# A change to a kernel

A Trainium2 kernel in Tile. Each change is traced through the code before it is run; then its result is given, and at the end why.

## The inputs

From the reference program:

~~~python
D_MODEL = 2048
BATCH = 1
SEQ = 256
DEPTH = 1
PLE_DIM = 256
ATTN_HEADS = 8
ATTN_HEAD_DIM = 128
ATTN_BLOCK = 128
MLSTM_HEADS = 4
MLSTM_QK_DIM = 128
MLSTM_V_DIM = 256
MLSTM_CHUNK = 64
CONV_WIDTH = 4
ATTN_WIDTH = ATTN_HEADS * ATTN_HEAD_DIM
MLSTM_QK_WIDTH = MLSTM_HEADS * MLSTM_QK_DIM
MLSTM_WIDTH = MLSTM_HEADS * MLSTM_V_DIM
MIX_WIDTH = ATTN_WIDTH + MLSTM_WIDTH
D_FF = -(-8 * D_MODEL // (3 * 256)) * 256
IN_WIDTHS = (ATTN_WIDTH, ATTN_WIDTH, ATTN_WIDTH, ATTN_HEADS,
             MLSTM_QK_WIDTH, MLSTM_QK_WIDTH, MLSTM_WIDTH, MLSTM_HEADS, MLSTM_HEADS, MLSTM_WIDTH)
IN_COLS = sum(IN_WIDTHS)
EPS = 1e-6
kernel_name = 'fox_mlstm_parallel_hybrid_block'
_first_inputs = setup_inputs
_narrow_inputs = setup_inputs
~~~

The reference program's inputs, by name, type and shape:

~~~text
x: float32 [1, 256, 2048]
p: float32 [1, 1, 256, 256]
w_norm_mix: float32 [1, 2048]
w_in: float32 [1, 2048, 6160]
fox_f_bias: float32 [1, 8]
q_norm_w: float32 [1, 128]
k_norm_w: float32 [1, 128]
mlstm_conv_w: float32 [1, 4, 1024]
mlstm_conv_b: float32 [1, 1024]
mlstm_i_bias: float32 [1, 4]
mlstm_f_bias: float32 [1, 4]
mlstm_out_norm_w: float32 [1, 1024]
w_out: float32 [1, 2048, 2048]
w_norm_ffn: float32 [1, 2048]
w_ffn_gate: float32 [1, 2048, 5632]
w_ffn_up: float32 [1, 2048, 5632]
w_ffn_down: float32 [1, 5632, 2048]
w_norm_ple: float32 [1, 2048]
w_ple_gate: float32 [1, 2048, 2048]
w_ple_proj: float32 [1, 256, 2048]
w_ple_post_norm: float32 [1, 2048]
~~~

## The kernel

This version passes the check below.

~~~python
from contextlib import ExitStack, contextmanager
import concourse.bass as bass
import concourse.tile as tile
from concourse import mybir
from concourse.masks import make_identity
F32 = mybir.dt.float32
F32R = mybir.dt.float32r
BF16 = mybir.dt.bfloat16
I32 = mybir.dt.int32
AF = mybir.ActivationFunctionType
ALU = mybir.AluOpType
AX = mybir.AxisListType
P = 128
EPS = 1e-6
NEG = -1e30
def block_kernel(ctx, tc, x, p, w_norm_mix, w_in, fox_f_bias, q_norm_w, k_norm_w, conv_w, conv_b,
                 i_bias, f_bias, out_norm_w, w_out, w_norm_ffn, w_gate, w_up, w_down, w_norm_ple,
                 w_ple_gate, w_ple_proj, w_ple_post, out):
    nc = tc.nc
    x, p, out = x[0], p[0, 0], out[0]
    w_in, w_out, w_gate, w_up, w_down = w_in[0], w_out[0], w_gate[0], w_up[0], w_down[0]
    w_ple_gate, w_ple_proj = w_ple_gate[0], w_ple_proj[0]
    D = x.shape[1]
    DFF = w_gate.shape[1]
    KD = D // P
    const = ctx.enter_context(tc.tile_pool(name="const", bufs=1))
    res = ctx.enter_context(tc.tile_pool(name="res", bufs=1))
    act = ctx.enter_context(tc.tile_pool(name="act", bufs=8))
    wpool = ctx.enter_context(tc.tile_pool(name="wpool", bufs=4))
    quads = ctx.enter_context(tc.tile_pool(name="quads", bufs=2))
    small = ctx.enter_context(tc.tile_pool(name="small", bufs=2))
    ps = ctx.enter_context(tc.tile_pool(name="ps", bufs=2, space=bass.MemoryType.PSUM))
    ident = const.tile([P, P], F32, name="ident")
    make_identity(nc, ident)
    rows_a = const.tile([16, P], F32, name="rows_a")
    nc.sync.dma_start(out=rows_a, in_=w_norm_mix[0].rearrange("(a c) -> a c", c=P))
    warm = const.tile([P, 1], F32, name="warm")
    nc.vector.memset(warm, 0.0)
    nc.scalar.activation(warm, warm, AF.Copy)
    xres = res.tile([P, 2, D], F32, name="xres")
    x_v = x.rearrange("(b p) k -> p b k", p=P)
    def load_x(c0, c1):
        nc.sync.dma_start(out=xres[:, :, c0:c1], in_=x_v[:, :, c0:c1])
    rows_b = const.tile([82, P], F32, name="rows_b")
    def load_rows_b():
        r0 = 0
        for src in (w_norm_ffn[0], w_norm_ple[0], out_norm_w[0], conv_w[0].rearrange("t c -> (t c)"), conv_b[0],
                    q_norm_w[0], k_norm_w[0]):
            nr = src.shape[0] // P
            nc.sync.dma_start(out=rows_b[r0:r0 + nr, :], in_=src.rearrange("(a c) -> a c", c=P))
            r0 += nr
        for c0, src in ((0, fox_f_bias[0]), (8, f_bias[0]), (12, i_bias[0])):
            nc.sync.dma_start(out=gb[:, c0:c0 + src.shape[0]], in_=src.partition_broadcast(P))
    gb = const.tile([P, 16], F32, name="gb")
    vec_a = const.tile([P, 16], F32, name="vec_a")
    vec_b = const.tile([P, 82], F32, name="vec_b")
    def load_vec(rows, vec, n):
        t = ps.tile([P, 512], F32, name="tr")
        nc.tensor.transpose(t[:, 0:n], rows, ident[0:n, 0:n])
        nc.vector.tensor_copy(vec, t[:, 0:n])
    v_ffn, v_ple, v_on, v_cw, v_cb = 0, 16, 32, 40, 72
    v_q, v_k = 80, 81
    @contextmanager
    def in_order(engines):
        traced = nc.cur_bb.bb.instructions
        start = len(traced)
        yield
        last = {}
        for ins in list(traced[start:]):
            if ins.engine in engines:
                if ins.engine in last:
                    tc.add_manual_dep(ins, last[ins.engine].name,
                                      mybir.DependencyInfo(mybir.DependencyClass.NoSync, mybir.DependencyReason.DATA),
                                      reason="in_order")
                last[ins.engine] = ins
    def rsqrt(y, ss, scale, shape):
        v = small.tile(shape, F32, name="rs_v")
        t = small.tile(shape, F32, name="rs_t")
        nc.vector.tensor_scalar(v, ss, scale, EPS, ALU.mult, ALU.add)
        nc.vector.tensor_scalar(t.bitcast(I32), v.bitcast(I32), 1, None, ALU.logical_shift_right)
        nc.vector.tensor_scalar(y.bitcast(I32), t.bitcast(I32), -1, 0x5f3759df, ALU.mult, ALU.add)
        for _ in range(3):
            nc.vector.tensor_tensor(t, y, y, op=ALU.mult)
            nc.vector.scalar_tensor_tensor(t, v, -0.5, t, op0=ALU.mult, op1=ALU.mult)
            nc.vector.scalar_tensor_tensor(y, t, 1.5, y, op0=ALU.add, op1=ALU.mult)
    def sumsq(dst, src):
        sq = small.tile([P, 512], BF16, name="sq")
        n = src.shape[-1]
        nc.scalar.activation(sq[:, 0:n], src, AF.Square, accum_out=dst)
    def new_act():
        return (act.tile([P, 4, 256], F32R, name="act_h"), act.tile([P, 4, 256], F32R, name="act_l"))
    def split(dst, k, nk, src, scale=None):
        hi, lo = dst[0][:, k:k + nk, :], dst[1][:, k:k + nk, :]
        if scale is None:
            nc.scalar.copy(hi, src)
            nc.vector.tensor_tensor(lo, src, hi.bitcast(F32), op=ALU.subtract)
        else:
            nc.scalar.activation(hi, src, AF.Copy, scale=scale)
            nc.vector.scalar_tensor_tensor(lo, src, scale, hi.bitcast(F32), op0=ALU.mult, op1=ALU.subtract)
    bg = []
    class Task:
        def __init__(self, steps, after=()):
            self.steps, self.after, self.done = steps, after, False
            bg.append(self)
        def step(self):
            if next(self.steps, bg) is bg:
                self.done = True
                bg.remove(self)
    def advance(count):
        for t in [t for t in bg if all(a.done for a in t.after)][:count]:
            t.step()
    made_by = {}
    def transpose_pair(srcs):
        t = ps.tile([P, 2, 256], F32, name="tr")
        for j in range(2):
            for b in range(2):
                nc.tensor.transpose(t[:, j, b * P:(b + 1) * P], srcs(b, j), ident)
        return t
    def transpose_in(dst, srcs, k0, scales):
        n = len(scales)
        for j0 in range(0, n, 2):
            if j0:
                yield
            t = transpose_pair(lambda b, j: srcs(b, j0 + j))
            if scales[j0] is None:
                split(dst, k0 + j0, 2, t)
            else:
                for j in range(2):
                    split(dst, k0 + j0 + j, 1, t[:, j:j + 1, :], scales[j0 + j])
    def block_transpose(dst, srcs):
        for b in range(2):
            src = srcs(b).rearrange("p (k c) -> p k c", c=P)
            for i in range(4):
                yield
                for j in range(4):
                    nc.vector.transpose(dst[32 * j:32 * j + 32, :, b * P + 32 * i:b * P + 32 * i + 32],
                                        src[32 * i:32 * i + 32, :, 32 * j:32 * j + 32])
    def scratch():
        return quads.tile([P, 4, 256], F32, name="quad")
    def split_by_blocks(dst, tmp, srcs, scales):
        yield from block_transpose(tmp, srcs)
        for k in range(0, 4, 2):
            yield
            if scales[k] is None:
                split(dst, k, 2, tmp[:, k:k + 2, :])
            else:
                for j in (k, k + 1):
                    split(dst, j, 1, tmp[:, j:j + 1, :], scales[j])
    def linear(w, acts, c0, n, pieces=None, before=None, load=None, width=2):
        po = [ps.tile([P, 512], F32, name=f"acc{b}") for b in range(2)]
        total = w.shape[0] // P
        if pieces is None:
            step = 1024 // n if n < 512 else 2
            pieces = [(k, min(step, total - k)) for k in range(0, total, step)]
        count = 0
        for kt, nk in pieces:
            if before is None:
                advance(width)
            def piece(name, dt):
                return wpool.tile([P, 1024], dt, name=name)[:, 0:nk * n].rearrange("p (k n) -> p k n", k=nk)
            if load is not None:
                load(kt)
            wr = piece("wr", F32)
            nc.sync.dma_start(out=wr, in_=w[kt * P:(kt + nk) * P, c0:c0 + n].rearrange("(k p) n -> p k n", p=P))
            wh, wl = piece("wh", F32R), piece("wl", F32R)
            nc.scalar.copy(wh, wr)
            nc.vector.tensor_tensor(wl, wr, wh.bitcast(F32), op=ALU.subtract)
            if before is not None:
                before(kt, nk)
            for j in range(nk):
                ah, al = acts[(kt + j) // 4]
                while id(ah) in made_by and not made_by[id(ah)].done:
                    advance(2)
                kk = (kt + j) % 4
                count += 1
                for b in range(2):
                    s = slice(b * P, (b + 1) * P)
                    nc.tensor.matmul(po[b][:, 0:n], ah[:, kk, s], wh[:, j, :], start=count == 1, stop=False)
                    nc.tensor.matmul(po[b][:, 0:n], ah[:, kk, s], wl[:, j, :], start=False, stop=False)
                    nc.tensor.matmul(po[b][:, 0:n], al[:, kk, s], wh[:, j, :], start=False, stop=count == total)
        return [t[:, 0:n] for t in po]
    with tc.tile_pool(name="mixp", bufs=1) as mp:
        acts_x = [new_act() for _ in range(4)]
        qs_w = const.tile([P, 1], F32, name="qs_w")
        ss_x = const.tile([P, 2, 4], F32, name="ss_x")
        rstd1 = const.tile([P, 2], F32, name="rstd1")
        x_cols = {0: 0, 1: 256, **{k: 256 + k * 128 for k in range(2, KD - 2, 2)}}
        def x_cols_at(kt):
            if kt in x_cols:
                load_x(x_cols[kt], x_cols[kt] + 256)
        x_pairs = iter(range(0, KD, 2))
        def x_pair():
            k = next(x_pairs, None)
            if k is not None:
                for _ in transpose_in(acts_x[k // 4], lambda b, j: xres[:, b, (k + j) * P:(k + j + 1) * P], k % 4,
                                      [vec_a[:, k + j:k + j + 1] for j in range(2)]):
                    pass
        def x_piece(kt, nk):
            if kt != 1:
                x_pair()
        def x_stats():
            for c in range(4):
                for b in range(2):
                    sumsq(ss_x[:, b, c:c + 1], xres[:, b, c * 512:(c + 1) * 512])
            ssr = small.tile([P, 2], F32, name="ssr")
            nc.vector.tensor_reduce(ssr, ss_x, axis=AX.X, op=ALU.add)
            rsqrt(rstd1, ssr, 1.0 / D, [P, 2])
        tasks = {}
        def params():
            load_rows_b()
            yield
            yield
            load_vec(rows_b, vec_b, 82)
            nc.vector.tensor_scalar(qs_w, vec_b[:, v_q:v_q + 1], float(P) ** -0.5, None, ALU.mult)
        def quad(name, bufs):
            return mp.tile([P, 4, 256], F32, name=name, bufs=bufs)
        def qk_norm(s, dT, vec):
            ss = small.tile([P, 2, 4], F32, name="ss_qk")
            rr = small.tile([P, 2, 4], F32, name="r_qk")
            for b in range(2):
                for h in range(4):
                    sumsq(ss[:, b, h:h + 1], s[:, b, h * P:(h + 1) * P])
                yield
            rsqrt(rr, ss, 1.0 / P, [P, 2, 4])
            for b in range(2):
                yield
                sv = s[:, b, :].rearrange("p (h d) -> p h d", d=P)
                nc.vector.tensor_tensor(sv, sv, rr[:, b, :].unsqueeze(2).broadcast_to([P, 4, P]), op=ALU.mult)
            for k in range(0, 4, 2):
                yield
                t = transpose_pair(lambda b, j: s[:, b, (k + j) * P:(k + j + 1) * P])
                nc.scalar.activation(dT[:, k:k + 2, :], t, AF.Copy, scale=vec)
        def qk_proj(c0, which, before=None):
            first = [(0, 1), (1, 1)] + [(k, 2) for k in range(2, KD, 2)]
            if before is None:
                po = linear(w_in, acts_x, c0, 512)
            else:
                with in_order((mybir.EngineType.Activation, mybir.EngineType.DVE)):
                    load_vec(rows_a, vec_a, 16)
                    po = linear(w_in, acts_x, c0, 512, before=before, load=x_cols_at, pieces=first)
                    x_stats()
                tasks["params"] = Task(params())
            s = quad("qs", 2).rearrange("p (b k) t -> p b (k t)", b=2)
            for b in range(2):
                nc.scalar.activation(s[:, b, :], po[b], AF.Copy, scale=rstd1[:, b:b + 1])
            dT = quad("qkT", 4)
            return dT, Task(qk_norm(s, dT, qs_w if which == "q" else vec_b[:, v_k:v_k + 1]), [tasks["params"]])
        q0 = qk_proj(0, "q", x_piece)
        k0 = qk_proj(1024, "k")
        sA = mp.tile([P, 2, 1032], F32, name="m8", bufs=3)
        sB = mp.tile([P, 2, 1032], F32, name="sB")
        for c in range(3):
            po = linear(w_in, acts_x, 3072 + c * 344, 344)
            for b in range(2):
                nc.scalar.activation(sA[:, b, c * 344:(c + 1) * 344], po[b], AF.Copy, scale=rstd1[:, b:b + 1])
        u = mp.tile([P, 8, 259], F32, name="m8", bufs=3)
        cv = mp.tile([P, 8, 256], F32, name="m8", bufs=3)
        nc.gpsimd.memset(u[:, :, 0:3], 0.0)
        def conv(j0):
            t = transpose_pair(lambda b, j: sA[:, b, 8 + (j0 + j) * P:8 + (j0 + j + 1) * P])
            nc.scalar.copy(u[:, j0:j0 + 2, 3:259], t)
            for ch in (j0, j0 + 1):
                for tap in range(4):
                    yield
                    if tap == 0:
                        nc.vector.tensor_scalar(cv[:, ch, :], u[:, ch, 0:256], vec_b[:, v_cw + ch:v_cw + ch + 1],
                                                vec_b[:, v_cb + ch:v_cb + ch + 1], ALU.mult, ALU.add)
                    else:
                        k = v_cw + tap * 8 + ch
                        nc.vector.scalar_tensor_tensor(cv[:, ch, :], u[:, ch, tap:tap + 256], vec_b[:, k:k + 1],
                                                       cv[:, ch, :], op0=ALU.mult, op1=ALU.add)
            yield
            nc.scalar.activation(u[:, j0:j0 + 2, 0:256], cv[:, j0:j0 + 2, :], AF.Sigmoid)
            yield
            nc.vector.scalar_tensor_tensor(cv[:, j0:j0 + 2, :], u[:, j0:j0 + 2, 0:256],
                                           float(P) ** -0.5 if j0 < 4 else 1.0, cv[:, j0:j0 + 2, :],
                                           op0=ALU.mult, op1=ALU.mult)
        convs = [Task(conv(j0), [tasks["params"]]) for j0 in range(0, 8, 2)]
        for c in range(3):
            po = linear(w_in, acts_x, 4104 + c * 344, 344)
            for b in range(2):
                nc.scalar.activation(sB[:, b, c * 344:(c + 1) * 344], po[b], AF.Copy, scale=rstd1[:, b:b + 1])
        ones = mp.tile([P, P], F32, name="ones")
        Ut = mp.tile([P, P], F32, name="Ut")
        Uc = mp.tile([P, P], F32, name="Uc")
        Un = mp.tile([P, P], F32, name="Un")
        Ch = mp.tile([P, P], F32, name="Ch")
        sel = mp.tile([44, 12], F32R, name="sel")
        identb = mp.tile([P, P], BF16, name="identb")
        maskb = mp.tile([P, P], BF16, name="maskb")
        nc.gpsimd.memset(ones, 1.0)
        nc.gpsimd.affine_select(out=Ut, in_=ones, compare_op=ALU.is_ge, fill=0.0, base=0, pattern=[[1, P]],
                                channel_multiplier=-1)
        nc.gpsimd.memset(Ch, -1.0)
        nc.gpsimd.affine_select(out=Ch, in_=Ch, compare_op=ALU.is_ge, fill=0.0, base=63, pattern=[[0, P]],
                                channel_multiplier=-1)
        nc.gpsimd.tensor_tensor(out=Uc, in0=Ut, in1=Ch, op=ALU.add)
        nc.gpsimd.tensor_tensor(out=Un, in0=Ut, in1=ones, op=ALU.subtract)
        nc.gpsimd.memset(maskb, 0.0)
        nc.gpsimd.affine_select(out=maskb, in_=maskb, compare_op=ALU.is_ge, fill=NEG, base=0, pattern=[[-1, P]],
                                channel_multiplier=1)
        make_identity(nc, identb)
        sel0 = mp.tile([44, 12], F32, name="sel0")
        nc.gpsimd.memset(sel0, 0.0)
        for base in (0, -32):
            nc.gpsimd.affine_select(out=sel0, in_=sel0, compare_op=ALU.not_equal, fill=1.0, base=base,
                                    pattern=[[-1, 12]], channel_multiplier=1)
        nc.gpsimd.tensor_copy(sel, sel0)
        z, iz, za, zs, zt, nl = (mp.tile([P, 2, 12], F32, name=n) for n in ("z", "iz", "za", "zs", "zt", "nl"))
        R = mp.tile([44, 384], F32R, name="R")
        ncT = mp.tile([P, 2, 4], F32, name="ncT")
        nBT = mp.tile([P, 2, 4], F32, name="nBT")
        nc.gpsimd.memset(iz, 0.0)
        nc.gpsimd.memset(R.bitcast(F32), 0.0)
        def gates():
            for b in range(2):
                nc.vector.tensor_tensor(z[:, b, 0:8], sA[:, b, 0:8], gb[:, 0:8], op=ALU.add)
                nc.vector.tensor_tensor(z[:, b, 8:12], sB[:, b, 1028:1032], gb[:, 8:12], op=ALU.add)
                nc.vector.tensor_tensor(iz[:, b, 8:12], sB[:, b, 1024:1028], gb[:, 12:16], op=ALU.add)
            nc.vector.scalar_tensor_tensor(za, z, -1.0, z, op0=ALU.mult, op1=ALU.max)
            nc.scalar.activation(za, za, AF.Exp, scale=-1.0)
            yield
            nc.vector.tensor_scalar(zt, za, 2.0, None, ALU.add)
            nc.vector.reciprocal(zt, zt)
            nc.vector.tensor_tensor(zs, za, zt, op=ALU.mult)
            nc.vector.tensor_tensor(za, zs, zs, op=ALU.mult)
            nc.vector.tensor_scalar(zt, za, 1.0 / 15, None, ALU.mult)
            yield
            for d in (13, 11, 9, 7, 5, 3):
                nc.vector.scalar_tensor_tensor(zt, zt, 1.0 / d, za, op0=ALU.add, op1=ALU.mult)
            nc.vector.scalar_tensor_tensor(zs, zt, 1.0, zs, op0=ALU.add, op1=ALU.mult)
            nc.vector.tensor_scalar(zt, z, -1.0, 0.0, ALU.mult, ALU.max)
            nc.vector.scalar_tensor_tensor(nl, zs, 2.0, zt, op0=ALU.mult, op1=ALU.add)
            yield
            pr = ps.tile([P, 512], F32, name="tr")
            for c0, terms in ((0, ((nl, 0, Uc), (iz, 0, ident))),
                              (128, ((nl, 0, Un), (nl, 1, Ch), (iz, 0, ident))),
                              (256, ((nl, 1, Uc), (iz, 1, ident)))):
                for i, (a, b, m) in enumerate(terms):
                    nc.tensor.matmul(pr[0:12, c0:c0 + P], a[:, b, :], m, start=i == 0, stop=i == len(terms) - 1)
            nc.scalar.copy(R[0:12, :], pr[0:12, 0:384])
            nc.vector.tensor_tensor(R[32:44, :], pr[0:12, 0:384], R[0:12, :].bitcast(F32), op=ALU.subtract)
            yield
            pt = ps.tile([P, 512], F32, name="tr")
            for b in range(2):
                nc.tensor.matmul(pt[:, b * 4:b * 4 + 4], Uc, nl[:, b, 8:12], start=True, stop=True)
            nc.tensor.matmul(pt[:, 8:12], Ut, nl[:, 0, 8:12], start=True, stop=True)
            nc.tensor.matmul(pt[:, 12:16], ones, nl[:, 0, 8:12], start=True, stop=False)
            nc.tensor.matmul(pt[:, 12:16], Ut, nl[:, 1, 8:12], start=False, stop=True)
            nc.vector.tensor_copy(ncT, pt[:, 0:8].rearrange("p (b h) -> p b h", b=2))
            nc.vector.tensor_copy(nBT, pt[:, 8:16].rearrange("p (b h) -> p b h", b=2))
        gates_done = Task(gates())
        NK = (P, 2 * P)
        def bias_mms(t, b, h, start):
            r0 = 0 if b == 0 else 128
            nc.tensor.matmul(t[:, b, 0:NK[b]], sel[:, h:h + 1].broadcast_to([44, P]), R[:, r0:r0 + NK[b]], start=start, stop=False)
            nc.tensor.matmul(t[:, b, b * P:(b + 1) * P], identb, maskb, start=False, stop=True)
        def transpose_probs(src):
            t = ps.tile([P, 512], F32, name="tr")
            nc.tensor.transpose(t[:, 0:128], src[:, 0, 0:P], ident)
            nc.tensor.transpose(t[:, 128:256], src[:, 1, 0:P], ident)
            nc.tensor.transpose(t[:, 256:384], src[:, 1, P:2 * P], ident)
            d = mp.tile([P, 384], F32, name="probT", bufs=2)
            nc.scalar.copy(d, t[:, 0:384])
            return d
        ssh = mp.tile([P, 2, 4], F32, name="ssh")
        rh = mp.tile([P, 2, 4], F32, name="rh")
        def mlstm(h):
            pD = ps.tile([P, 2, 256], F32, name="sc")
            for b in range(2):
                bias_mms(pD, b, 8 + h, True)
            pS = ps.tile([P, 2, 256], F32, name="sc")
            for b in range(2):
                nc.tensor.matmul(pS[:, b, 0:NK[b]], cv[:, h, b * P:(b + 1) * P], cv[:, 4 + h, 0:NK[b]], start=True, stop=True)
            mx = small.tile([P, 2], F32, name="mx")
            eb = small.tile([P, 2], F32, name="eb")
            em = small.tile([P, 2], F32, name="em")
            den = small.tile([P, 2], F32, name="den")
            for b in range(2):
                nc.vector.tensor_reduce(mx[:, b:b + 1], pD[:, b, 0:NK[b]], axis=AX.X, op=ALU.max)
            nc.vector.tensor_tensor(mx, mx, ncT[:, :, h], op=ALU.subtract)
            nc.vector.scalar_tensor_tensor(mx, nBT[:, :, h], -1.0, mx, op0=ALU.mult, op1=ALU.max)
            nc.vector.scalar_tensor_tensor(eb, ncT[:, :, h], -1.0, mx, op0=ALU.mult, op1=ALU.subtract)
            nc.scalar.activation(em, mx, AF.Exp, scale=-1.0)
            W = mp.tile([P, 2, 256], F32, name="prob", bufs=2)
            for b in range(2):
                nc.scalar.activation(W[:, b, 0:NK[b]], pD[:, b, 0:NK[b]], AF.Exp, bias=eb[:, b:b + 1])
                nc.vector.scalar_tensor_tensor(W[:, b, 0:NK[b]], pS[:, b, 0:NK[b]], 1.0, W[:, b, 0:NK[b]],
                                               op0=ALU.mult, op1=ALU.mult, accum_out=den[:, b:b + 1])
            nc.vector.scalar_tensor_tensor(den, den, -1.0, den, op0=ALU.mult, op1=ALU.max)
            nc.vector.tensor_tensor(den, den, em, op=ALU.max)
            nc.vector.reciprocal(den, den)
            yield
            WT = transpose_probs(W)
            yield
            ph = ps.tile([P, 2, 256], F32, name="tr")
            vs = slice(h * 256, (h + 1) * 256)
            nc.tensor.matmul(ph[:, 0, :], WT[:, 0:128], sB[:, 0, vs], start=True, stop=True)
            nc.tensor.matmul(ph[:, 1, :], WT[:, 128:256], sB[:, 0, vs], start=True, stop=False)
            nc.tensor.matmul(ph[:, 1, :], WT[:, 256:384], sB[:, 1, vs], start=False, stop=True)
            for b in range(2):
                nc.scalar.activation(hm[:, b, vs], ph[:, b, :], AF.Copy, scale=den[:, b:b + 1])
                sumsq(ssh[:, b, h:h + 1], hm[:, b, vs])
        hm = mp.tile([P, 2, 1024], F32, name="m8", bufs=3)
        def hm_norm():
            rsqrt(rh, ssh, 1.0 / 256, [P, 2, 4])
            yield
        heads = [Task(mlstm(h), [gates_done] + convs) for h in range(4)]
        hm_done = Task(hm_norm(), heads)
        acts_m = [None] * 4
        def attn(h, qT, kT, v):
            t = ps.tile([P, 2, 256], F32, name="sc")
            for b in range(2):
                nc.tensor.matmul(t[:, b, 0:NK[b]], qT[:, h % 4, b * P:(b + 1) * P], kT[:, h % 4, 0:NK[b]], start=True,
                                 stop=False)
                bias_mms(t, b, h, False)
            nm = small.tile([P, 2], F32, name="nm")
            rsum = small.tile([P, 2], F32, name="rsum")
            pb = mp.tile([P, 2, 256], F32, name="prob", bufs=2)
            for b in range(2):
                nc.vector.tensor_reduce(nm[:, b:b + 1], t[:, b, 0:NK[b]], axis=AX.X, op=ALU.max, negate=True)
                nc.scalar.activation(pb[:, b, 0:NK[b]], t[:, b, 0:NK[b]], AF.Exp, bias=nm[:, b:b + 1],
                                     accum_out=rsum[:, b:b + 1])
            nc.vector.reciprocal(rsum, rsum)
            for b in range(2):
                nc.vector.tensor_scalar(pb[:, b, 0:NK[b]], pb[:, b, 0:NK[b]], rsum[:, b:b + 1], None, ALU.mult)
            yield
            pT = transpose_probs(pb)
            yield
            o = ps.tile([P, 1, 256], F32, name="tr")
            vs = slice((h % 4) * P, (h % 4 + 1) * P)
            nc.tensor.matmul(o[:, 0, :], v[:, 0, vs], pT[:, 0:256], start=True, stop=False)
            nc.tensor.matmul(o[:, 0, 128:256], v[:, 1, vs], pT[:, 256:384], start=False, stop=True)
            split(acts_m[h // 4], h % 4, 1, o)
        for half in range(2):
            (qT, q_done), (kT, k_done) = (qk_proj(512, "q"), qk_proj(1536, "k")) if half else (q0, k0)
            po = linear(w_in, acts_x, 2048 + half * 512, 512)
            v = mp.tile([P, 2, 512], F32, name="v", bufs=2)
            for b in range(2):
                nc.scalar.activation(v[:, b, :], po[b], AF.Copy, scale=rstd1[:, b:b + 1])
            acts_m[half] = new_act()
            for h in range(4):
                made_by[id(acts_m[half][0])] = Task(attn(half * 4 + h, qT, kT, v), [q_done, k_done, gates_done])
        sg = mp.tile([P, 2, 1024], F32, name="m8", bufs=3)
        def gated(c, po):
            for b in range(2):
                nc.scalar.activation(sg[:, b, c * 512:(c + 1) * 512], po[b], AF.Sigmoid, scale=rstd1[:, b:b + 1])
            for b in range(2):
                for h in (2 * c, 2 * c + 1):
                    vs = slice(h * 256, (h + 1) * 256)
                    nc.vector.scalar_tensor_tensor(sg[:, b, vs], hm[:, b, vs], rh[:, b, h:h + 1], sg[:, b, vs],
                                                   op0=ALU.mult, op1=ALU.mult)
            yield
            yield from transpose_in(acts_m[2 + c], lambda b, j: sg[:, b, c * 512 + j * P:c * 512 + (j + 1) * P], 0,
                                    [vec_b[:, v_on + c * 4 + j:v_on + c * 4 + j + 1] for j in range(4)])
        for c in range(2):
            po = linear(w_in, acts_x, 5136 + c * 512, 512)
            acts_m[2 + c] = new_act()
            made_by[id(acts_m[2 + c][0])] = Task(gated(c, po), [hm_done])
        def residual(w, acts, voff, name, pieces=None, blocks=False):
            ss = const.tile([P, 2, 4], F32, name="ss_" + name)
            rstd = const.tile([P, 2], F32, name="rstd_" + name)
            def after(c, dst):
                scales = [vec_b[:, voff + c * 4 + j:voff + c * 4 + j + 1] for j in range(4)]
                if blocks:
                    yield from split_by_blocks(dst, scratch(), lambda b: xres[:, b, c * 512:(c + 1) * 512], scales)
                else:
                    yield
                    yield from transpose_in(dst, lambda b, j: xres[:, b, c * 512 + j * P:c * 512 + (j + 1) * P], 0, scales)
                for b in range(2):
                    sumsq(ss[:, b, c:c + 1], xres[:, b, c * 512:(c + 1) * 512])
                if c == 3:
                    ssr = small.tile([P, 2], F32, name="ssr")
                    nc.vector.tensor_reduce(ssr, ss, axis=AX.X, op=ALU.add)
                    rsqrt(rstd, ssr, 1.0 / D, [P, 2])
            nxt = []
            for c in range(4):
                cs = slice(c * 512, (c + 1) * 512)
                po = linear(w, acts, c * 512, 512, pieces=pieces, width=1 if pieces else 2)
                for b in range(2):
                    nc.vector.tensor_tensor(xres[:, b, cs], po[b], xres[:, b, cs], op=ALU.add)
                nxt.append(new_act())
                made_by[id(nxt[c][0])] = Task(after(c, nxt[c]))
            return nxt, rstd
        acts_h, rstd2 = residual(w_out, acts_m, v_ffn, "ffn")
    NG = DFF // 512
    with tc.tile_pool(name="ffnp", bufs=1) as fp:
        acts_g = []
        def after_up(dst, gg):
            yield from split_by_blocks(dst, scratch(), lambda b: gg[b], [None] * 4)
        for c in range(NG):
            pg = linear(w_gate, acts_h, c * 512, 512, width=1)
            gg = [None, None]
            for b in range(2):
                gg[b] = fp.tile([P, 512], F32, name=f"gg{b}", bufs=2)
                r = rstd2[:, b:b + 1]
                nc.scalar.activation(gg[b], pg[b], AF.Sigmoid, scale=r)
                nc.vector.scalar_tensor_tensor(gg[b], pg[b], r, gg[b], op0=ALU.mult, op1=ALU.mult)
            pu = linear(w_up, acts_h, c * 512, 512, width=1)
            for b in range(2):
                nc.vector.scalar_tensor_tensor(gg[b], pu[b], rstd2[:, b:b + 1], gg[b], op0=ALU.mult, op1=ALU.mult)
            if c < 4:
                acts_g.append(new_act())
            else:
                acts_g.append((fp.tile([P, 4, 256], F32R, name=f"gh{c}"), fp.tile([P, 4, 256], F32R, name=f"gl{c}")))
            made_by[id(acts_g[c][0])] = Task(after_up(acts_g[c], gg))
        p_sb = fp.tile([P, 512], F32, name="gg0", bufs=2).rearrange("p (b k) -> p b k", b=2)
        nc.sync.dma_start(out=p_sb, in_=p.rearrange("(b p) k -> p b k", p=P))
        acts_p = (fp.tile([P, 2, 256], F32R, name="ph"), fp.tile([P, 2, 256], F32R, name="pl"))
        for _ in transpose_in(acts_p, lambda b, j: p_sb[:, b, j * P:(j + 1) * P], 0, [None] * 2):
            pass
        e = []
        def e_norm():
            ss_e = const.tile([P, 2, 4], F32, name="ss_e")
            rstd_e = const.tile([P, 2], F32, name="rstd_e")
            for c in range(4):
                for b in range(2):
                    sumsq(ss_e[:, b, c:c + 1], e[c][:, b, :])
                yield
            ssr = small.tile([P, 2], F32, name="ssr")
            nc.vector.tensor_reduce(ssr, ss_e, axis=AX.X, op=ALU.add)
            rsqrt(rstd_e, ssr, 1.0 / D, [P, 2])
            for c in range(4):
                cs = slice(c * 512, (c + 1) * 512)
                wpost = fp.tile([P, 512], F32, name="wpost")
                nc.sync.dma_start(out=wpost, in_=w_ple_post[0, cs].partition_broadcast(P))
                for b in range(2):
                    yield
                    nc.vector.scalar_tensor_tensor(e[c][:, b, :], e[c][:, b, :], rstd_e[:, b:b + 1], wpost,
                                                   op0=ALU.mult, op1=ALU.mult)
        def e_chunks():
            for c in range(4):
                po = linear(w_ple_proj, [acts_p], c * 512, 512)
                e.append(act.tile([P, 2, 512], F32, name="act_h"))
                for b in range(2):
                    nc.scalar.copy(e[c][:, b, :], po[b])
            Task(e_norm())
        order = [(k, 2) for k in list(range(16, 4 * NG, 2)) + list(range(0, 16, 2))]
        acts_h3, rstd3 = residual(w_down, acts_g, v_ple, "ple", pieces=order, blocks=True)
        e_chunks()
        out_v = out.rearrange("(b p) n -> p b n", p=P)
        for c0, n in ((0, 512), (512, 512), (1024, 512), (1536, 256), (1792, 256)):
            cs = slice(c0, c0 + n)
            po = linear(w_ple_gate, acts_h3, c0, n)
            for b in range(2):
                g = fp.tile([P, 512], F32, name=f"gg{b}", bufs=2)[:, 0:n]
                nc.scalar.activation(g, po[b], AF.Sigmoid, scale=rstd3[:, b:b + 1])
                nc.vector.tensor_tensor(g, g, e[c0 // 512][:, b, c0 % 512:c0 % 512 + n], op=ALU.mult)
                nc.vector.tensor_tensor(g, g, xres[:, b, cs], op=ALU.add)
                (nc.scalar if b else nc.sync).dma_start(out=out_v[:, b, cs], in_=g)
_INS = ['x', 'p', 'w_norm_mix', 'w_in', 'fox_f_bias', 'q_norm_w', 'k_norm_w', 'mlstm_conv_w', 'mlstm_conv_b',
        'mlstm_i_bias', 'mlstm_f_bias', 'mlstm_out_norm_w', 'w_out', 'w_norm_ffn', 'w_ffn_gate', 'w_ffn_up',
        'w_ffn_down', 'w_norm_ple', 'w_ple_gate', 'w_ple_proj', 'w_ple_post_norm']
_OUTS = [((1, 256, 2048), 'float32')]
def kernel(**inputs):
    import numpy as _np
    import concourse.bacc as _bacc
    import concourse.tile as _tile
    from concourse import mybir as _mybir
    from concourse.bass_utils import run_bass_kernel_spmd as _run
    nc = _bacc.Bacc("TRN2", target_bir_lowering=False, num_devices=1, dynamic_dma_scratch_size=2048)
    arrays, args = {}, []
    for name in _INS:
        a = _np.ascontiguousarray(inputs[name])
        arrays[f"in_{name}_dram"] = a
        args.append(nc.dram_tensor(f"in_{name}_dram", a.shape, _mybir.dt.from_np(a.dtype), kind="ExternalInput").ap())
    for i, (shape, dtype) in enumerate(_OUTS):
        dt = _mybir.dt.from_np(_np.dtype(dtype))
        args.append(nc.dram_tensor(f"out_{i}_dram", shape, dt, kind="ExternalOutput").ap())
    with _tile.TileContext(nc) as tc, ExitStack() as ctx:
        block_kernel(ctx, tc, *args)
    r = _run(nc, [arrays], core_ids=[0])
    return r.results[0]["out_0_dram"]
~~~

## The check

Each version is built for the chip and then run in the instruction-level simulator with its race detector on. The run must end, and the outputs must be finite and agree with the reference within bounds. A version can fail by a data race, a semaphore race, a deadlock, NaN or inf, wrong values, a read of memory that it has not written, or a refusal by the build. The simulator fills memory that was never written with NaN and refuses most reads of bytes that still belong to an earlier tile. Tile gives a tile its slot at its first write; tiles of one tag take their slots in the order in which the code first writes them, while other ready work may be reordered; a deadlock over slots is found when the kernel is built.

## Change 1, to the kernel above

~~~diff
--- before.py
+++ after.py
@@ -32,13 +32,12 @@
     ps = ctx.enter_context(tc.tile_pool(name="ps", bufs=2, space=bass.MemoryType.PSUM))
     ident = const.tile([P, P], F32, name="ident")
     make_identity(nc, ident)
-    rows_a = const.tile([16, P], F32, name="rows_a")
-    nc.sync.dma_start(out=rows_a, in_=w_norm_mix[0].rearrange("(a c) -> a c", c=P))
     warm = const.tile([P, 1], F32, name="warm")
     nc.vector.memset(warm, 0.0)
     nc.scalar.activation(warm, warm, AF.Copy)
     xres = res.tile([P, 2, D], F32, name="xres")
     x_v = x.rearrange("(b p) k -> p b k", p=P)
+    rows_a = const.tile([16, P], F32, name="rows_a")
     def load_x(c0, c1):
         nc.sync.dma_start(out=xres[:, :, c0:c1], in_=x_v[:, :, c0:c1])
     rows_b = const.tile([82, P], F32, name="rows_b")
@@ -89,14 +88,17 @@
         nc.scalar.activation(sq[:, 0:n], src, AF.Square, accum_out=dst)
     def new_act():
         return (act.tile([P, 4, 256], F32R, name="act_h"), act.tile([P, 4, 256], F32R, name="act_l"))
-    def split(dst, k, nk, src, scale=None):
-        hi, lo = dst[0][:, k:k + nk, :], dst[1][:, k:k + nk, :]
-        if scale is None:
+    def split(dst, k, nk, src, scales=None):
+        if scales is None:
+            hi, lo = dst[0][:, k:k + nk, :], dst[1][:, k:k + nk, :]
             nc.scalar.copy(hi, src)
             nc.vector.tensor_tensor(lo, src, hi.bitcast(F32), op=ALU.subtract)
-        else:
-            nc.scalar.activation(hi, src, AF.Copy, scale=scale)
-            nc.vector.scalar_tensor_tensor(lo, src, scale, hi.bitcast(F32), op0=ALU.mult, op1=ALU.subtract)
+            return
+        for j in range(nk):
+            nc.scalar.activation(dst[0][:, k + j, :], src[:, j, :], AF.Copy, scale=scales[j])
+        for j in range(nk):
+            nc.vector.scalar_tensor_tensor(dst[1][:, k + j, :], src[:, j, :], scales[j],
+                                           dst[0][:, k + j, :].bitcast(F32), op0=ALU.mult, op1=ALU.subtract)
     bg = []
     class Task:
         def __init__(self, steps, after=()):
@@ -116,17 +118,12 @@
             for b in range(2):
                 nc.tensor.transpose(t[:, j, b * P:(b + 1) * P], srcs(b, j), ident)
         return t
-    def transpose_in(dst, srcs, k0, scales):
-        n = len(scales)
+    def transpose_in(dst, srcs, k0, n, scales=None):
         for j0 in range(0, n, 2):
             if j0:
                 yield
             t = transpose_pair(lambda b, j: srcs(b, j0 + j))
-            if scales[j0] is None:
-                split(dst, k0 + j0, 2, t)
-            else:
-                for j in range(2):
-                    split(dst, k0 + j0 + j, 1, t[:, j:j + 1, :], scales[j0 + j])
+            split(dst, k0 + j0, 2, t, scales and scales[j0:j0 + 2])
     def block_transpose(dst, srcs):
         for b in range(2):
             src = srcs(b).rearrange("p (k c) -> p k c", c=P)
@@ -137,15 +134,11 @@
                                         src[32 * i:32 * i + 32, :, 32 * j:32 * j + 32])
     def scratch():
         return quads.tile([P, 4, 256], F32, name="quad")
-    def split_by_blocks(dst, tmp, srcs, scales):
+    def split_by_blocks(dst, tmp, srcs, scales=None):
         yield from block_transpose(tmp, srcs)
         for k in range(0, 4, 2):
             yield
-            if scales[k] is None:
-                split(dst, k, 2, tmp[:, k:k + 2, :])
-            else:
-                for j in (k, k + 1):
-                    split(dst, j, 1, tmp[:, j:j + 1, :], scales[j])
+            split(dst, k, 2, tmp[:, k:k + 2, :], scales and scales[k:k + 2])
     def linear(w, acts, c0, n, pieces=None, before=None, load=None, width=2):
         po = [ps.tile([P, 512], F32, name=f"acc{b}") for b in range(2)]
         total = w.shape[0] // P
@@ -188,16 +181,19 @@
         def x_cols_at(kt):
             if kt in x_cols:
                 load_x(x_cols[kt], x_cols[kt] + 256)
+            if kt == 0:
+                nc.sync.dma_start(out=rows_a, in_=w_norm_mix[0].rearrange("(a c) -> a c", c=P))
         x_pairs = iter(range(0, KD, 2))
         def x_pair():
             k = next(x_pairs, None)
             if k is not None:
-                for _ in transpose_in(acts_x[k // 4], lambda b, j: xres[:, b, (k + j) * P:(k + j + 1) * P], k % 4,
+                for _ in transpose_in(acts_x[k // 4], lambda b, j: xres[:, b, (k + j) * P:(k + j + 1) * P], k % 4, 2,
                                       [vec_a[:, k + j:k + j + 1] for j in range(2)]):
                     pass
         def x_piece(kt, nk):
-            if kt != 1:
-                x_pair()
+            if kt == 0:
+                load_vec(rows_a, vec_a, 16)
+            x_pair()
         def x_stats():
             for c in range(4):
                 for b in range(2):
@@ -235,8 +231,7 @@
             if before is None:
                 po = linear(w_in, acts_x, c0, 512)
             else:
-                with in_order((mybir.EngineType.Activation, mybir.EngineType.DVE)):
-                    load_vec(rows_a, vec_a, 16)
+                with in_order((mybir.EngineType.PE, mybir.EngineType.Activation, mybir.EngineType.DVE)):
                     po = linear(w_in, acts_x, c0, 512, before=before, load=x_cols_at, pieces=first)
                     x_stats()
                 tasks["params"] = Task(params())
@@ -451,7 +446,7 @@
                     nc.vector.scalar_tensor_tensor(sg[:, b, vs], hm[:, b, vs], rh[:, b, h:h + 1], sg[:, b, vs],
                                                    op0=ALU.mult, op1=ALU.mult)
             yield
-            yield from transpose_in(acts_m[2 + c], lambda b, j: sg[:, b, c * 512 + j * P:c * 512 + (j + 1) * P], 0,
+            yield from transpose_in(acts_m[2 + c], lambda b, j: sg[:, b, c * 512 + j * P:c * 512 + (j + 1) * P], 0, 4,
                                     [vec_b[:, v_on + c * 4 + j:v_on + c * 4 + j + 1] for j in range(4)])
         for c in range(2):
             po = linear(w_in, acts_x, 5136 + c * 512, 512)
@@ -466,7 +461,7 @@
                     yield from split_by_blocks(dst, scratch(), lambda b: xres[:, b, c * 512:(c + 1) * 512], scales)
                 else:
                     yield
-                    yield from transpose_in(dst, lambda b, j: xres[:, b, c * 512 + j * P:c * 512 + (j + 1) * P], 0, scales)
+                    yield from transpose_in(dst, lambda b, j: xres[:, b, c * 512 + j * P:c * 512 + (j + 1) * P], 0, 4, scales)
                 for b in range(2):
                     sumsq(ss[:, b, c:c + 1], xres[:, b, c * 512:(c + 1) * 512])
                 if c == 3:
@@ -487,7 +482,7 @@
     with tc.tile_pool(name="ffnp", bufs=1) as fp:
         acts_g = []
         def after_up(dst, gg):
-            yield from split_by_blocks(dst, scratch(), lambda b: gg[b], [None] * 4)
+            yield from split_by_blocks(dst, scratch(), lambda b: gg[b])
         for c in range(NG):
             pg = linear(w_gate, acts_h, c * 512, 512, width=1)
             gg = [None, None]
@@ -507,7 +502,7 @@
         p_sb = fp.tile([P, 512], F32, name="gg0", bufs=2).rearrange("p (b k) -> p b k", b=2)
         nc.sync.dma_start(out=p_sb, in_=p.rearrange("(b p) k -> p b k", p=P))
         acts_p = (fp.tile([P, 2, 256], F32R, name="ph"), fp.tile([P, 2, 256], F32R, name="pl"))
-        for _ in transpose_in(acts_p, lambda b, j: p_sb[:, b, j * P:(j + 1) * P], 0, [None] * 2):
+        for _ in transpose_in(acts_p, lambda b, j: p_sb[:, b, j * P:(j + 1) * P], 0, 2):
             pass
         e = []
         def e_norm():
~~~

### Trace

1. The diff, hunk by hunk.
 - `rows_a` keeps its `const` tile, but its DMA leaves the head of the kernel.
 - `split` takes a list `scales` and emits `nk` ACT ops, then `nk` DVE ops, on 2-D slices.
 - `transpose_in` gains a count `n`, with `scales` optional.
 - `split_by_blocks` takes optional `scales`.
 - `x_cols_at` issues the `rows_a` DMA at `kt == 0`.
 - `x_pair` passes `2`. `x_piece` calls `load_vec` at `kt == 0` and now also runs a pair at `kt == 1`.
 - `in_order` adds PE, and `load_vec` before `linear` goes.
 - Four callers are adapted: `gated`, `residual`, `after_up` and the `acts_p` loop.

2. Is `rows_a` written before it is read? For the first piece, `linear` runs `load(kt)`, which is `x_cols_at(0)`. It emits `load_x(0, 256)` and then `dma_start(out=rows_a, ...)`, giving 2048/128 = 16 rows of 128, the shape [16, 128]. After the weight split comes `before(kt, nk)`, which is `x_piece(0, 1)`, whose first line is `load_vec(rows_a, vec_a, 16)`. The transpose is traced after the DMA, so Tile records a read-after-write and places the wait. `rows_a` is defined in `block_kernel` ahead of the closures, so the name resolves. No other line reads `rows_a`.

3. Is `vec_a` written before its first use? `load_vec` copies `t[:, 0:16]` into `vec_a` on DVE. Only then does `x_piece` call `x_pair()`, whose scales are `vec_a[:, 0:1]` and `vec_a[:, 1:2]`. ACT's read of a DVE result is cross-engine, and its dependency is recorded from the trace. `vec_a` appears nowhere else outside this loop.

4. Loop by hand, `first` = (0,1), (1,1), (2,2), (4,2), ..., (14,2): 9 pieces, while `x_pairs` gives 8 values 0, 2, ..., 14.
 - kt=0: loads columns 0..255; the pair k=0 reads columns 0..255.
 - kt=1: `x_cols[1]` = 256, loads 256..511; pair k=2 reads (2+j)*128, that is 256..511.
 - kt=2: `x_cols[2]` = 256+256 = 512; pair k=4 reads 512..767.
 - kt=8: loads 1280..1535; pair k=10 reads 1280..1535.
 - kt=12: loads 256+1536 = 1792..2047; pair k=14 reads 1792..2047.
 - kt=14: `x_cols` has no 14, because `range(2, 14, 2)` ends at 12; `next` returns None and nothing is emitted.
 Each pair reads exactly the columns loaded in its own trip. The old code ran one trip later from kt=2 on, so the new schedule uses up the slack without passing the load.

5. Do the matmuls find their activations? At kt=0 they read `acts_x[0]` slot 0, written by pair 0; at kt=1 slot 1, also pair 0. At kt=2 they read slots 2 and 3, written by pair k=2 in the kt=1 trip. At kt=14 they read `acts_x[3]` slots 2 and 3, written by k=14 in the kt=12 trip. All writes precede the reads in trace order. If tracking treats the whole of `acts_x[0]` as one region, the kt=1 split would wait for kt=0's matmuls, which precede it, so only time is lost.

6. Can the PE chain close a cycle? `add_manual_dep(ins, last[...].name, ...)` chains each PE instruction to its predecessor in trace order, as already done for ACT and DVE. Every edge so formed points backwards in the trace. Slot waits must then also point backwards.
 - Tag `tr`, 2 slots: the sequence is `load_vec`, pair 0, pair 2, ... The third tile (pair 2) waits for readers of the first, namely the DVE copy into `vec_a`, traced earlier. The fourth waits on pair 0's four split ops, also earlier.
 - Tags `wr`, `wh`, `wl`, 4 slots: the fifth piece (kt=6) waits for kt=0's readers, whose last ones are its six matmuls, traced four trips before.
 - Tags `acc0`/`acc1`: one tile each here. `act_h`/`act_l`: four of eight slots.
 - `sq`, 2 slots: `x_stats` writes and discards them on ACT alone.
 Every edge runs backwards in one sequential order, so no cycle arises. Nothing before this block waits on PE: `make_identity` needs no tensor work.

7. Does a PE instruction between open accumulation groups harm `acc`? Transposes now sit between matmuls of an unfinished group. The Trainium skill says a first matmul clears bits over its own 2 KiB bank and quadrants. Tag `tr` has banks distinct from `acc0` and `acc1`: 4 tags × 2 slots × 2 KiB = 16 KiB, all 8 banks, and two live tiles never share one. The interleaving existed in the old code too, with a different offset.

8. The new `split` operands. `src[:, j, :]` of a [128, 2, 256] PSUM or SBUF tile is [128, 256]; `dst[0][:, k + j, :]` is [128, 256] in F32R. `scales[j]` is [128, 1] in SBUF. DVE takes one PSUM tensor (`src`) and one SBUF tensor, which respects the limit of one PSUM tensor input. All start at partition 0. For k=2, `k + j` reaches 3, inside 4.

9. Does grouping ACT, ACT, DVE, DVE alter a hazard? DVE op j reads `dst[0][:, k + j, :]` written by ACT op j, recorded. ACT and DVE both read the same `tr` bank; that pair would collide if concurrent, but Tile serialises two engines on a bank within a tensor. Slices of one tile are one tensor, so that line closes it.

10. Callers. `gated` and `residual` pass `0, 4` with four scales; slices `[0:2]`, `[2:4]`. `acts_p` passes `0, 2`, and `None and ...` yields None, giving the unscaled branch on a [P, 2, 256] destination. `after_up` omits `scales`, again unscaled. `attn` calls `split(..., 1, o)`, unscaled with `nk` = 1. No caller uses the old positional layout. Yield points match the old ones, so tasks advance as before.

11. Space: `rows_a` only moves in the same `const` pool; no tile is added or resized.

12. Weighing. No fault was found. The riskiest new access is pair k=2 at kt=1, reading columns loaded in the same trip; `x_cols = {0: 0, 1: 256, ...}` with `load(kt)` ahead of `before(kt, nk)` closes it. The PE chain is next, closed by trace-order edges. What remains is unseen builder behaviour with manual edges on PE. The forecast is a pass.

Verdict before the run: it passes the check (chance of passing: 92 in 100).

### Result

The version passed the check.

## Why change 1 passed

A near version produced NaN or inf:

~~~text
NonfiniteError: tr_104 has 2048 nan elements, 100%
~~~

From that version to this one:

~~~diff
--- before.py
+++ after.py
@@ -192,4 +192,6 @@
                     pass
         def x_piece(kt, nk):
+            if kt == 0:
+                load_vec(rows_a, vec_a, 16)
             x_pair()
         def x_stats():
@@ -231,5 +233,4 @@
             else:
                 with in_order((mybir.EngineType.PE, mybir.EngineType.Activation, mybir.EngineType.DVE)):
-                    load_vec(rows_a, vec_a, 16)
                     po = linear(w_in, acts_x, c0, 512, before=before, load=x_cols_at, pieces=first)
                     x_stats()
~~~

The change could most easily have broken at `rows_a`. Its DMA now sits in `x_cols_at`, which `linear` runs through `load(kt)` at `kt == 0`, so any read written before `linear` precedes the only write. The line that keeps it right is `load_vec(rows_a, vec_a, 16)` under `if kt == 0` in `x_piece`. `linear` calls `before(kt, nk)` after `load(kt)`, so the transpose follows the DMA, and Tile, which tracks accesses in the order written, adds the wait. `x_pair()` comes next and reads a `vec_a` already written.

The near version kept `load_vec` ahead of `linear`. There the read has no earlier write, and the later DMA becomes a write after that read. The message gives `tr_104`, 2048 NaN elements, 100%. The transpose output `t[:, 0:n]` with n = 16 is 128 × 16 = 2048, so `tr_104` is very likely that tile; the message does not name `rows_a`. Unwritten memory holds NaN in the simulator (the check states this), and the transpose carries it into `t[:, 0:n]`.

The rule, from the code order and Tile's tracking, is that in straight code, of the writes to its tile, a read waits only for those written before it.

The trace in hindsight. The forecast was right. Step 2 decided it, following `load(kt)`, then `before(kt, nk)`, then `load_vec`.

Step 3, "`vec_a` appears nowhere else outside this loop": its tile is created outside, at `vec_a = const.tile([P, 16], F32, name="vec_a")`; only its reads are confined to `x_pair`.

Step 6, of `wr`, `wh` and `wl`, "whose last ones are its six matmuls": `wr` is read only by `nc.scalar.copy(wh, wr)` and the subtract. The six matmuls split into four on `wh` and two on `wl`.

Step 12 called pair k=2 the riskiest; the near run shows only that a wrong `rows_a` order, which step 2 had ruled out, does break the kernel; no run here breaks pair k=2. The pass settles the doubt over manual edges on PE for this build and run. A chip run: not run.

To carry over. When a load moves into a callback of a loop, check that every read of its tile is written after the call that now issues the load, since in straight code, of the writes to that tile, Tile's tracking makes a read wait only for those written earlier.
